# Delta-rule, attention and mixture-of-experts network forward pass for 256 tokens

A Trainium2 kernel in Tile, and a series of changes to it. Each change is traced through the code, then its result is given.

Weights stream from HBM into `raw` tiles, `split` cuts them into F32R high and low parts, and TensorE accumulates three products per weight chunk in PSUM banks. For the delta rule, `pre` builds masked, decayed key products, their transposes `PT` and the compact 16×16 diagonal blocks `Cd`, and `diag` solves those blocks by forward substitution into `Yc`. `inverse` spreads `Yc` into a block-diagonal `Y` and doubles the block size through b = 16, 32, 64, using products through `Z` and the transposed copy `Yt`. In this part PSUM is split into the tags `mm` (2 banks), `s` (3) and `g` (3), and Tile derives every wait and slot reuse from the accesses to the tiles. Attention, feed-forward and expert stages follow with the same weight streaming.

## The inputs

The reference program's inputs, by name, type and shape:

~~~text
x: float32 [1, 256, 1024]
meta_tokens: float32 [16, 1024]
pre_mix_norm: float32 [1, 1024]
w_in: float32 [1, 1024, 8280]
conv_w: float32 [1, 4, 3072]
a_log: float32 [1, 8]
dt_bias: float32 [1, 8]
gdn_norm: float32 [1, 128]
w_branch_gdn: float32 [1, 1024, 1024]
w_branch_dsa: float32 [1, 1024, 1024]
w_out: float32 [1, 1024, 1024]
post_mix_norm: float32 [1, 1024]
pre_mlp_norm: float32 [1, 1024]
w_up: float32 [1, 1024, 4096]
w_down: float32 [1, 4096, 1024]
post_mlp_norm: float32 [1, 1024]
mem_2: float32 [1, 256, 1024]
positions_2: int32 [1, 256]
w_in_a_2: float32 [1, 1024, 2560]
conv_a_2: float32 [1, 3, 768]
w_q_b_2: float32 [1, 1024, 1024]
w_kv_shared_2: float32 [1024, 1536]
w_mem_kv_2: float32 [2, 1024, 512]
w_o_2: float32 [2, 1024, 1024]
ln1_g_2: float32 [2, 1024]
ln1_b_2: float32 [2, 1024]
ln2_g_2: float32 [2, 1024]
ln2_b_2: float32 [2, 1024]
w_gu_dense_2: float32 [1, 1024, 5632]
w_down_dense_2: float32 [1, 2816, 1024]
w_router_2: float32 [1, 1024, 8]
w_gu_moe_2: float32 [1, 8, 1024, 5632]
w_down_moe_2: float32 [1, 8, 2816, 1024]
~~~

## The kernel

This version passes the check below. Parts that the changes do not touch are left out, as marked.

~~~python
import math
from contextlib import ExitStack
import numpy as np
import concourse.bass as bass
import concourse.tile as tile
from concourse import mybir
F32 = mybir.dt.float32
F32R = mybir.dt.float32r
I32 = mybir.dt.int32
U32 = mybir.dt.uint32
AF = mybir.ActivationFunctionType
ALU = mybir.AluOpType
AX = mybir.AxisListType
PSUM = bass.MemoryType.PSUM
D = 1024
T = 272
NM = 16
EPS = 1e-6
LN_EPS = 1e-5
ALPHA = float(4 ** 0.25)
CH = 2048
NRAW, NHL, NLATE, NT = 3, 3, 4, 5
BLK = ((0, 16), (16, 128), (144, 128))
def _cols(spec):
    out, o = {}, 0
    for name, n in spec:
        out[name] = slice(o, o + n)
        o += n
    return out, o
CST, NCST = _cols([
    ("ident", 128), ("u", 128), ("ones", 128), ("m16", 128), ("d16", 16),
    ("nm16", 128), ("bu", 128),
    ("sel", 31), ("mhead", 8), ("r16", 128), ("iota1", 128), ("us", 128), ("before", 64), ("mpair", 2),
])
def _consts():
    c = np.zeros((128, NCST), np.float32)
    i = np.arange(128)
    r, q = i[:, None], i[None, :]
    def put(name, m):
        c[:, CST[name]] = m
    def off(b):
        return -((r // (2 * b) == q // (2 * b)) & (r // b < q // b)).astype(np.float32)
    put("ident", r == q)
    put("u", r <= q)
    put("us", r < q)
    put("ones", np.ones((128, 128)))
    put("m16", r // 16 == q // 16)
    put("d16", r % 16 == np.arange(16)[None, :])
    put("nm16", off(16))
    put("bu", (r // 16 == q // 16) & (r <= q))
    s = np.zeros((128, 31))
    s[:, 15] = 1
    put("sel", s)
    put("mhead", r // 16 == np.arange(8)[None, :])
    put("r16", (r == q % 16) & (r < 16))
    put("iota1", np.broadcast_to(q + 1, (128, 128)))
    put("before", np.broadcast_to((np.arange(64) % 8 < np.arange(64) // 8)[None], (128, 64)))
    h = (np.isin(i // 8, (1, 5)) | (i >= 80)).astype(np.float32)
    put("mpair", np.stack([1 - h, h], 1))
    return c
def _rope():
    pos = np.arange(T, dtype=np.float32)
    def tab(dim):
        half = dim // 2
        inv = (np.float32(10000.0) ** (-np.arange(0, dim, 2, dtype=np.float32) / np.float32(dim))).astype(np.float32)
        row = np.arange(128) % dim
        ang = (pos[None, :] * inv[row % half][:, None]).astype(np.float32)
        sign = np.where(row < half, 1.0, -1.0)[:, None]
        return np.cos(ang.astype(np.float64)), np.sin(ang.astype(np.float64)) * sign
    a, b = tab(128)
    c, d = tab(64)
    return np.stack([a, b, c, d], 1).astype(np.float32)
ROWS, NROWS = _cols([("a_log", 8), ("dt_bias", 8), ("gdn", 128), ("post_mix", D), ("post_mlp", D)])
FM, NFM = _cols([("pre_mix", 8), ("pre_mlp", 8)])
def build(tc, a, out):
# ... lines 76 to 78 left out
    def nm(s):
        uid[0] += 1
        return f"{s}_{uid[0]}"
    def pool(name, bufs=1, space=None, st=es, side=None):
        kw = dict(name=name, bufs=bufs, reuse_waits="tile")
        if side is not None:
            kw["side"] = side
        if space is not None:
            kw["space"] = space
        return st.enter_context(tc.tile_pool(**kw))
# ... lines 89 to 91 left out
    def ring(kind, n, **kw):
        x = (pool(nm(kind), n, **kw), [count[0]] * n)
        rings[kind].append(x)
        kw["st"].callback(rings[kind].remove, x)
    def slot(kind):
        p, taken = min(rings[kind], key=lambda x: x[1][0])
        count[0] += 1
        taken.append(count[0])
        taken.pop(0)
        return p
# ... lines 102 to 104 left out
    def new_psum():
        psx[0] = es.enter_context(ExitStack())
        psx[1] = pool("ps", 1, PSUM, st=psx[0])
    new_psum()
    mm = nc.tensor.matmul
    def bank(tag, bufs):
        return psx[1].tile([128, 512], F32, tag=tag, name=nm(tag), bufs=bufs)
    def load(ap):
        r = slot("raw").tile([128, CH], F32, tag="raw", name=nm("raw"))
        n = ap.shape[-1]
        nc.sync.dma_start(r[:, :n], ap.to_broadcast([128, n]) if ap.shape[0] == 1 else ap)
        return r
    def split(src):
        n = src.shape[-1]
        p = slot("hl")
        h = p.tile([128, CH // 2], F32R, tag="wh", name=nm("wh"))[:, :n]
        l = p.tile([128, CH // 2], F32R, tag="wl", name=nm("wl"))[:, :n]
        nc.scalar.copy(h, src)
        nc.vector.tensor_sub(l, src, h.bitcast(F32))
        return h, l
    def wtiles(dram, n0, n1):
        i = n0
        while i < n1:
            c = i // 2
            w = min(2 * c + 2, n1) - 2 * c
            r = load(dram[c][:, : w * 1024])
            for j in range(i - 2 * c, w):
                h, l = split(r[:, j * 1024:(j + 1) * 1024])
                yield i, h.rearrange("p (k c) -> p k c", k=8), l.rearrange("p (k c) -> p k c", k=8)
                i += 1
    def wprod(dram, n0, n1, xh, xl, ts):
        for i, h, l in wtiles(dram, n0, n1):
            o = bank("mm", 2)
            wmm(o[:, :ts.stop - ts.start], h, l, xh, xl, ts)
            yield i, o
    def wmm(o, h, l, xh, xl, ts):
        for k in range(8):
            mm(o, h[:, k], xh[:, k, ts], start=k == 0, stop=False)
            mm(o, h[:, k], xl[:, k, ts], start=False, stop=False)
            mm(o, l[:, k], xh[:, k, ts], start=False, stop=k == 7)
    def xmm(o, xh, xl, h, l, first, last):
        mm(o, xh, h, start=first, stop=False)
        mm(o, xl, h, start=False, stop=False)
        mm(o, xh, l, start=False, stop=last)
    cst = cp.tile([128, NCST], F32, name="cst")
    def C(name):
        return cst[:, CST[name]]
    ident = C("ident")
    def tr(o, i, k=128):
        nc.tensor.transpose(o, i, ident[:k, :k])
    smp = pool("small", 3)
    def small(shape, tag, bufs=None, dt=F32):
        kw = {} if bufs is None else dict(bufs=bufs)
        return smp.tile(shape, dt, tag=tag, name=nm(tag), **kw)
    epst = {}
    def eps(v):
        if v not in epst:
            epst[v] = cp.tile([128, 1], F32, name=nm("eps"))
            nc.gpsimd.memset(epst[v], v)
        return epst[v]
    def rsqrt(dst, src, mul, add):
        w = small([128] + list(src.shape)[1:], f"rw{src.free_size()}")[:src.shape[0]]
        nc.scalar.activation(w, src, AF.Sqrt, scale=float(mul), bias=eps(add)[:src.shape[0]])
        nc.vector.reciprocal(dst, w)
    def warm(f, after):
        w = small([1, 1], "warm")
        nc.scalar.activation(w, after, f, scale=0.0, bias=eps(EPS)[:1])
    b1 = es.enter_context(ExitStack())
    xp = pool("x1", 1, st=b1)
    fm = cp.tile([128, NFM], F32, name="fm")
    cw = xp.tile([128, 24, 4], F32, name="cw")
    rows = xp.tile([128, 144], F32, name="rows")
    xTH = xp.tile([128, 8, T], F32R, name="xTH", tag="xTH")
    xTL = xp.tile([128, 8, T], F32R, name="xTL", tag="xTL")
    with ExitStack() as st:
        p = pool("pre", 2, st=st)
        x0 = p.tile([128, 3, D], F32, name="x0", bufs=1)
# ... lines 182 to 186 left out
        xn = p.tile([128, 3, D], F32, name="xn", bufs=1)
# ... lines 188 to 190 left out
        for b in (1, 2, 0):
            n = BLK[b][1]
            junk = p.tile([128, D], F32, tag="junk", name=nm("junk"))
# ... lines 194 to 201 left out
            else:
                nc.scalar.mul(xn[:n, b], x0[:n, b], rs[:n])
        for k in range(8):
            o = bank("s", 3)
            for b, (c0, n) in enumerate(BLK):
                tr(o[:, c0:c0 + n], xn[:n, b, k * 128:(k + 1) * 128], n)
            g = fm[:, FM["pre_mix"]][:, k:k + 1]
            nc.scalar.activation(xTH[:, k], o[:, :T], AF.Copy, scale=g)
            nc.vector.scalar_tensor_tensor(xTL[:, k], o[:, :T], g, xTH[:, k].bitcast(F32), ALU.mult, ALU.subtract)
    gst = b1.enter_context(ExitStack())
    ydp = pool("yd", 3, st=gst)
    ydH = ydp.tile([128, 8, 256], F32R, tag="yd", name="ydH")
    ydL = ydp.tile([128, 8, 256], F32R, tag="yd", name="ydL")
    gp = pool("g1", 1, st=gst)
    kT = gp.tile([128, 8, T], F32, name="kT")
    qT = gp.tile([128, 8, T], F32, name="qT")
    vtok = gp.tile([128, 2, 8, 128], F32, name="vtok")
    vm = gp.tile([128, 8, NM], F32, name="vm")
    S = gp.tile([128, 8, 128], F32, name="S")
    sm = gp.tile([128, 3, 24], F32, name="sm")
# ... lines 222 to 225 left out
    av = dp.tile([128, 3, 256], F32, name="av")
    rope = dp.tile([128, 4, T], F32, name="rope")
# ... lines 228 to 244 left out
    ikz = dp.tile([128, 2, T], F32, name="ikz")
    nc.gpsimd.memset(ikz, 0.0)
    akT = dp.tile([128, 2, T], F32, name="akT")
    iqT = dp.tile([128, 4, 256], F32, name="iqT")
    aqT = dp.tile([128, 8, 256], F32, name="aqT")
    wi = dp.tile([128, 2, 8], F32, name="wi")
    nc.vector.tensor_scalar_mul(wi, sm[:, 1:3, 16:24], float(512 ** -0.5))
    def rotate(o, n, tab, half, dst):
        cos = rope[:, tab, T - n:]
        sin = rope[:, tab + 1, T - n:]
        rt = dw.tile([128, T], F32, tag="rt", name=nm("rt"))
        ct = dw.tile([128, T], F32, tag="ct", name=nm("ct"))
# ... lines 257 to 277 left out
    for b in range(2):
        nk = 144 + 128 * b
        qs = slice(b * 128, b * 128 + 128)
        sc = dw.tile([128, T], F32, tag="sc", name=nm("sc"))
        for h in range(8):
# ... lines 283 to 286 left out
            else:
                rl = dw.tile([128, T], F32, tag="rl", name=nm("rl"))
# ... lines 289 to 295 left out
        bias = dw.tile([128, T], F32, tag="bias", name=nm("bias"))
        nc.vector.tensor_scalar(bias[:, :nk], sc[:, :nk], -2e38, -1e30, ALU.is_gt, ALU.mult)
        nc.gpsimd.affine_select(bias[:, :nk], bias[:, :nk], [[-1, nk]], ALU.is_ge, -1e30, 16 + 128 * b, 1)
        for kv in range(2):
            pr = dw.tile([128, 4, T], F32, tag="pr", name=nm("pr"))
# ... lines 301 to 316 left out
            for j, (c0, n) in enumerate(kb):
# ... lines 318 to 320 left out
                pt = dw.tile([128, 512], F32, tag=f"pt{j}", name=nm("pt"), bufs=1)
# ... lines 322 to 329 left out
            o3 = o.rearrange("p (i q) -> p i q", i=4)
            nc.scalar.copy(ydH[:, kv * 4:kv * 4 + 4, qs], o3)
            nc.vector.tensor_sub(ydL[:, kv * 4:kv * 4 + 4, qs], o3, ydH[:, kv * 4:kv * 4 + 4, qs].bitcast(F32))
    ssq = bank("g", 3)
    def conv(o, ci, dst):
        acc = cvp.tile([128, T], F32, tag="acc", name=nm("acc"))
        th = cvp.tile([128, T], F32, tag="th", name=nm("th"))
        nc.scalar.activation(acc, o[:, :T], AF.Copy, scale=cw[:, ci, 3:4])
        for s in (1, 2, 3):
            nc.vector.scalar_tensor_tensor(acc[:, s:], o[:, :T - s], cw[:, ci, 3 - s:4 - s], acc[:, s:], ALU.mult, ALU.add)
        nc.scalar.activation(th, acc, AF.Tanh)
        nc.vector.scalar_tensor_tensor(dst, th, 1.0, acc, ALU.add, ALU.mult)
    after = []
    for i, h, l in wtiles(a["w_wf"], 15, 39):
# ... lines 344 to 349 left out
        if g < 2:
            dst = (kT, qT)[g][:, hd]
            conv(o, (8 + hd, hd)[g], dst)
            sq = cvp.tile([128, T], F32, tag="sq", name=nm("sq"), bufs=4)
            nc.scalar.activation(sq, dst, AF.Square)
            after.append(lambda i=i, sq=sq: mm(ssq[:16, :T], C("sel")[:, 15 - i:31 - i], sq, start=i == 0, stop=i == 15))
        else:
            vt = cvp.tile([128, T], F32, tag="sq", name=nm("vt"), bufs=4)
            conv(o, 16 + hd, vt)
            nc.vector.tensor_copy(vm[:, hd], vt[:, 0:16])
            def vtr(hd=hd, vt=vt):
                o2 = bank("s", 3)
                for b in range(2):
                    tr(o2[:, b * 128:(b + 1) * 128], vt[:, 16 + b * 128:144 + b * 128])
                nc.scalar.copy(vtok[:, :, hd, :], o2[:, :256].rearrange("p (b c) -> p b c", b=2))
            after.append(vtr)
    for f in after:
# ... lines 367 to 369 left out
    ss3 = gs.tile([128, 3, 16], F32, name="ss3")
# ... lines 371 to 374 left out
    for b, (c0, n) in enumerate(BLK):
        tr(o[:n, b * 16:(b + 1) * 16], ssr[:16, c0:c0 + n], 16)
        nc.vector.tensor_copy(ss3[:n, b], o[:n, b * 16:(b + 1) * 16])
    r3 = gs.tile([128, 3, 16], F32, name="r3")
    rsqrt(r3, ss3, 1.0, EPS)
    beta = gs.tile([128, 3, 8], F32, name="beta")
    gg = gs.tile([128, 3, 8], F32, name="gg")
# ... lines 382 to 384 left out
    ea = small([128, 8], "ea")
    nc.scalar.activation(t1, sm[:, :, 0:8], AF.Exp, scale=-1.0)
    nc.vector.tensor_scalar_add(t1, t1, 1.0)
    nc.vector.reciprocal(beta, t1)
    nc.scalar.activation(ea, rows[:, 0:8], AF.Exp)
    nc.vector.tensor_add(t2, sm[:, :, 8:16], rows[:, 8:16].unsqueeze(1).to_broadcast([128, 3, 8]))
    nc.scalar.activation(t3, t2, AF.Abs)
    nc.scalar.activation(t3, t3, AF.Exp, scale=-1.0)
    nc.scalar.activation(t3, t3, AF.Ln, bias=1.0)
    nc.vector.scalar_tensor_tensor(t3, t2, 0.0, t3, ALU.max, ALU.add)
    nc.vector.scalar_tensor_tensor(gg, t3, -1.0, ea.unsqueeze(1).to_broadcast([128, 3, 8]), ALU.mult, ALU.mult)
    pk = small([128, 24], "pk", 1)
    nc.vector.tensor_copy(pk[:16, 0:8], beta[:16, 0])
# ... lines 398 to 401 left out
    pk2 = small([128, 3, 8], "pk2", 1)
    nc.vector.tensor_mul(pk2, o[:, 0:24].rearrange("p (a b) -> p a b", a=3), C("mhead").unsqueeze(1).to_broadcast([128, 3, 8]))
    mcol = gs.tile([128, 3], F32, name="mcol")
    nc.vector.tensor_reduce(mcol, pk2, AX.X, ALU.add)
    o = bank("s", 3)
    o2 = bank("s", 3)
    for b in (1, 2):
        mm(o[:, (b - 1) * 8:b * 8], C("u"), gg[:, b], start=True, stop=True)
        mm(o2[:, (b - 1) * 8:b * 8], C("ones"), gg[:, b], start=True, stop=True)
    mm(o[:, 16:17], C("bu"), mcol[:, 1:2], start=True, stop=True)
    mm(o2[:, 16:24], C("ones")[:16], gg[:16, 0], start=True, stop=True)
    gc = gs.tile([128, 17], F32, name="gc")
    ngc = gs.tile([128, 17], F32, name="ngc")
    gl = gs.tile([128, 24], F32, name="gl")
# ... lines 416 to 418 left out
    egl = gs.tile([128, 8], F32, name="egl")
# ... lines 420 to 422 left out
    glm = small([128, 1], "glm", 1)
    nc.vector.tensor_reduce(glm, pk3, AX.X, ALU.add)
    rk = gs.tile([128, 17], F32, name="rk")
    bt = gs.tile([128, 17], F32, name="bt")
    ssk = gs.tile([128, 17], F32, name="ssk")
# ... lines 428 to 432 left out
    rki = gs.tile([128, 17], F32, name="rki")
    nc.vector.reciprocal(rki, rk)
    sP = gs.tile([128, 17], F32, name="sP")
    vs = gs.tile([128, 17], F32, name="vs")
    vt_ = gs.tile([128, 17], F32, name="vt_")
# ... lines 438 to 446 left out
    def gt(n, tag, bufs):
        if n == 1:
            return gw.tile([128, 1, 128], F32, tag="one", name=nm(tag), bufs=5)
        return gw.tile([128, n, 128], F32, tag=tag, name=nm(tag), bufs=bufs)
    def tmp(n):
        return gt(n, "t", NT)
    def bc(ap, n):
        return ap.unsqueeze(1).to_broadcast([128, n, 128])
    def v3(ap, n):
        return ap[:, :n * 128].rearrange("p (a b) -> p a b", a=n)
    Zs = [gs.tile([128, 4, 128], F32, name=nm("Z")) for _ in range(2)]
    zn = [0]
    for z in Zs:
        nc.gpsimd.memset(z, 0.0)
    def gbank():
        return bank("g", 3)
    NP = 17
    Cd = gs.tile([128, NP, 16], F32, name="Cd")
    Yc = gs.tile([128, NP, 16], F32, name="Yc")
    def pre(n, p0, kap, qap, gcol, U, col):
        leading = qap is None
        o = gbank()
        for i in range(n):
            mm(o[:, i * 128:(i + 1) * 128], gcol(i).to_broadcast([128, 128]), U, start=True, stop=True)
        dt = tmp(n)
        for i in range(n):
            nc.vector.tensor_scalar(dt[:, i], o[:, i * 128:(i + 1) * 128], ngc[:, col + i:col + i + 1], 0.0, ALU.add, ALU.min)
        nc.scalar.activation(dt, dt, AF.Exp)
        if leading:
            nc.vector.tensor_mul(dt, dt, bc(U, n))
        else:
            nc.gpsimd.affine_select(dt, dt, [[0, n], [1, 128]], ALU.is_ge, 0.0, 0, -1)
        eg = None
        if not leading:
            eg = tmp(n)
            nc.scalar.activation(eg, v3(o, n), AF.Exp)
        o = gbank()
        for i in range(n):
            mm(o[:, i * 128:(i + 1) * 128], kap(i), kap(i), start=True, stop=True)
        P = tmp(n)
        for i in range(n):
            nc.vector.scalar_tensor_tensor(P[:, i], o[:, i * 128:(i + 1) * 128], sP[:, col + i:col + i + 1], dt[:, i], ALU.mult, ALU.mult)
        at = None
        if not leading:
            o = gbank()
            for i in range(n):
                mm(o[:, i * 128:(i + 1) * 128], kap(i), qap(i), start=True, stop=True)
            at = gt(n, "at", 4)
            for i in range(n):
                nc.vector.scalar_tensor_tensor(at[:, i], o[:, i * 128:(i + 1) * 128], rk[:, col + i:col + i + 1], dt[:, i], ALU.mult, ALU.mult)
        o = gbank()
        for i in range(n):
            tr(o[:, i * 128:(i + 1) * 128], P[:, i])
        PT = gt(n, "PT", 4)
        nc.scalar.copy(PT, v3(o, n))
        x = tmp(n)
        nc.vector.tensor_mul(x, PT, bc(C("m16"), n))
        nc.vector.tensor_reduce(Cd[:, p0:p0 + n], x.rearrange("p i (b j) -> p i j b", j=16), AX.X, ALU.add)
        return PT, at, eg
    def diag():
        d = C("d16").unsqueeze(1).to_broadcast([128, NP, 16])
        nc.gpsimd.tensor_copy(Yc, d)
        nc.vector.scalar_tensor_tensor(Cd, d, 1.0, Cd, ALU.subtract, ALU.mult)
        nc.vector.tensor_add(Cd, Cd, d)
        for q in range(1, 16):
            r = small([128, NP, 16], "dr", 2)[:, :, :q + 1]
            nc.scalar.activation(r, Cd[:, :, :q + 1], AF.Copy, scale=C("d16")[:, q:q + 1])
            o = gbank()[:, :NP * (q + 1)].rearrange("p (i j) -> p i j", j=q + 1)
            mm(o, C("m16"), r, start=True, stop=True)
            t = small([128, NP, 16], "dg", 1)[:, :, :q + 1]
            nc.vector.tensor_mul(t, o, Yc[:, :, :q + 1])
            nc.vector.tensor_reduce(Yc[:, :, q], t, AX.X, ALU.add)
    def blocks(n, p0):
        Y = gt(n, "Y", 3)
        m = C("m16").rearrange("p (b j) -> p b j", j=16).unsqueeze(1).to_broadcast([128, n, 8, 16])
        nc.vector.tensor_mul(Y.rearrange("p i (b j) -> p i b j", j=16), Yc[:, p0:p0 + n].unsqueeze(2).to_broadcast([128, n, 8, 16]), m)
        return Y
    def inverse(n, p0, PT):
        Y = blocks(n, p0)
        Yt = gt(n, "Yt", 2)
        def turn(dst, src):
            nc.vector.transpose(dst.rearrange("p i q -> p (i q)"), src.rearrange("p i q -> p (i q)"))
        turn(Yt, Y)
        for b in (16, 32, 64):
            def half(ap, t):
                return ap.rearrange("p i (c t b) -> p i c t b", t=2, b=b)[:, :, :, t]
            def mulh(l, r):
                o = gbank()
                for i in range(n):
                    mm(o[:, i * 64:(i + 1) * 64].rearrange("p (c b) -> p c b", b=b), l[:, i], r[:, i], start=True, stop=True)
                return o[:, :n * 64].rearrange("p (i c b) -> p i c b", i=n, b=b)
            Z = Zs[zn[0] % 2]
            zn[0] += 1
            o = mulh(PT, half(Y, 1))
            nc.scalar.copy(half(Z, 1), o)
            w = mulh(Yt, half(Z, 1))
            if b == 16:
                x = tmp(n)[:, :, :64].rearrange("p i (c b) -> p i c b", b=b)
                mk = C("nm16").rearrange("p (c t b) -> p c t b", t=2, b=b)[:, :, 1].unsqueeze(1).to_broadcast([128, n, 4, b])
                nc.vector.tensor_mul(x, w, mk)
                nc.vector.tensor_add(half(Y, 1), half(Y, 1), x)
                turn(Yt, Y)
                continue
            for c in range(64 // b):
                lo, hi = slice(2 * b * c, 2 * b * c + b), slice(2 * b * c + b, 2 * b * c + 2 * b)
                nc.vector.tensor_scalar_mul(Y[lo, :, hi], w[lo, :, c], -1.0)
                if b == 32:
                    nc.vector.transpose(Yt[hi, :, lo], Y[lo, :, hi])
        return Y
    kml = small([128, 128], "kml", 1)
    nc.vector.tensor_copy(kml.rearrange("p (h t) -> p h t", h=8), kT[:, :, 0:16])
    pre(1, 16, lambda i: kml, None, lambda i: mcol[:, 1:2], C("bu"), 16)
    pres, kts = {}, {}
    for ch in (1, 2):
        c0 = BLK[ch][0]
        tk = slice(c0, c0 + 128)
        for hg in range(2):
# ... lines 564 to 569 left out
            if ch == 1:
                o = bank("s", 3)
                for i in range(4):
                    tr(o[:, i * 128:(i + 1) * 128], kT[:, h0 + i, tk])
                kts[hg] = gt(4, "kt", 2)
                nc.scalar.copy(kts[hg], v3(o, 4))
            nc.gpsimd.tensor_mul(kT[:, hs, tk], kT[:, hs, tk], eg)
            nc.gpsimd.tensor_mul(qT[:, hs, tk], qT[:, hs, tk], eg)
            for i in range(4):
                nc.vector.tensor_scalar_mul(vtok[:, ch - 1, h0 + i], vtok[:, ch - 1, h0 + i], rki[:, col + i:col + i + 1])
    diag()
    Ym = blocks(1, 16)
    o = bank("s", 3)
    tr(o[:, 0:128], vm.rearrange("p h t -> p (h t)"))
    tr(o[:, 128:256], kml)
    rm = small([128, 128], "rm", 1)
    nc.vector.tensor_scalar_mul(rm, o[:, 0:128], rki[:, 16:17])
    ktm = small([128, 128], "ktm", 1)
    nc.scalar.copy(ktm, o[:, 128:256])
    o = bank("s", 3)
    mm(o[:, 0:128], Ym[:, 0], rm, start=True, stop=True)
    vtm = small([128, 128], "vtm", 1)
    nc.vector.tensor_scalar_mul(vtm, o[:, 0:128], vt_[:, 16:17])
    vmx = [tmp(4) for _ in range(2)]
    for h in range(8):
        nc.vector.tensor_scalar_mul(vmx[h // 4][:, h % 4], vtm, C("mhead")[:, h:h + 1])
    for hg in range(2):
        o = bank("s", 3)
        mm(o, ktm, vmx[hg], start=True, stop=True)
        nc.scalar.copy(S[:, hg * 4:hg * 4 + 4], v3(o, 4))
    for ch in (1, 2):
        c0 = BLK[ch][0]
        tk = slice(c0, c0 + 128)
        Xs = [inverse(4, (ch - 1) * 8 + hg * 4, pres[ch, hg][0]) for hg in range(2)]
        for hg in range(2):
# ... lines 605 to 610 left out
            for i in range(4):
                mm(o[:, i * 128:(i + 1) * 128], kT[:, h0 + i, tk], S[:, h0 + i], start=True, stop=True)
            nc.vector.tensor_sub(v, v, v3(o, 4))
            o = bank("s", 3)
            for i in range(4):
                mm(o[:, i * 128:(i + 1) * 128], X[:, i], v[:, i], start=True, stop=True)
            V = tmp(4)
            nc.vector.tensor_mul(V, v3(o, 4), vs[:, col:col + 4].unsqueeze(2).to_broadcast([128, 4, 128]))
            if ch == 1:
                Vt = tmp(4)
                nc.vector.tensor_mul(Vt, v3(o, 4), vt_[:, col:col + 4].unsqueeze(2).to_broadcast([128, 4, 128]))
            o = bank("s", 3)
            for i in range(4):
                mm(o[:, i * 128:(i + 1) * 128], qT[:, h0 + i, tk], S[:, h0 + i], start=True, stop=False)
                mm(o[:, i * 128:(i + 1) * 128], at[:, i], V[:, i], start=False, stop=True)
            nc.scalar.copy(v, v3(o, 4))
            if ch == 1:
                o = bank("s", 3)
                for i in range(4):
                    mm(o[:, i * 128:(i + 1) * 128], kts[hg][:, i], Vt[:, i], start=True, stop=True)
                for i in range(4):
                    nc.vector.scalar_tensor_tensor(S[:, h0 + i], S[:, h0 + i], egl[:, h0 + i:h0 + i + 1], o[:, i * 128:(i + 1) * 128], ALU.mult, ALU.add)
    mid = es.enter_context(ExitStack())
    mp = pool("mid", 1, st=mid, side="right")
    mw = pool("midw", 2, st=mid, side="right")
    db = mp.tile([128, 8, 256], F32, name="db")
    zg = mp.tile([128, 2, 8, 128], F32, name="zg")
    for i, h, l in wtiles(a["w_br"], 0, 8):
        o = bank("mm", 2)
        wmm(o[:, :256], h, l, ydH, ydL, slice(0, 256))
        nc.scalar.copy(db[:, i], o[:, :256])
    for n in range(2):
        os_ = [bank("mm", 2) for _ in range(2)]
# ... lines 644 to 653 left out
        for b in range(2):
            hz = zg[:, b, n * 4:n * 4 + 4].rearrange("p a b -> p (a b)")
            tz = mw.tile([128, 512], F32, tag="tz", name=nm("tz"), bufs=1)
            nc.scalar.mul(hz, os_[b], 0.5)
            nc.scalar.activation(tz, os_[b], AF.Tanh, scale=0.5)
            nc.vector.scalar_tensor_tensor(hz, tz, 1.0, hz, ALU.add, ALU.mult)
            nc.gpsimd.tensor_mul(zg[:, b, n * 4:n * 4 + 4], zg[:, b, n * 4:n * 4 + 4], rows[:, 16:144].unsqueeze(1).to_broadcast([128, 4, 128]))
    ga = ydp.tile([128, 8, 256], F32, tag="yd", name="ga")
    for i, h, l in wtiles(a["w_wf"], 39, 55):
# ... lines 663 to 665 left out
        if i < 8:
            tb = mw.tile([128, 256], F32, tag="tb", name=nm("tb"))
            nc.scalar.activation(tb, o[:, :256], AF.Tanh, scale=0.5)
            nc.vector.scalar_tensor_tensor(db[:, i], tb, 1.0, db[:, i], ALU.add, ALU.mult)
        else:
            nc.scalar.activation(ga[:, i - 8], o[:, :256], AF.Tanh, scale=0.5)
    yTH = ydp.tile([128, 8, 256], F32R, tag="yd", name="yTH")
    yTL = ydp.tile([128, 8, 256], F32R, tag="yd", name="yTL")
    for ch in (1, 2):
        os1 = small([128, 8], "os1")
        for h in range(8):
            jk = mw.tile([128, 128], F32, tag="jk", name=nm("jk"))
# ... lines 678 to 686 left out
        for hg in range(2):
            o = bank("s", 3)
            for i in range(4):
                tr(o[:, i * 128:(i + 1) * 128], vtok[:, ch - 1, hg * 4 + i])
            d = slice((ch - 1) * 128, ch * 128)
            o3 = o.rearrange("p (i q) -> p i q", i=4)
            nc.scalar.copy(yTH[:, hg * 4:hg * 4 + 4, d], o3)
            nc.vector.tensor_sub(yTL[:, hg * 4:hg * 4 + 4, d], o3, yTH[:, hg * 4:hg * 4 + 4, d].bitcast(F32))
    mTH = xp.tile([128, 8, T], F32R, name="mTH", tag="xTH")
    mTL = xp.tile([128, 8, T], F32R, name="mTL", tag="xTL")
    for i, h, l in wtiles(a["w_br"], 8, 16):
# ... lines 698 to 700 left out
        mt = mw.tile([128, 256], F32, tag="tb", name=nm("mt"))
        nc.vector.scalar_tensor_tensor(mt, ga[:, i], 1.0, o[:, :256], ALU.add, ALU.mult)
        nc.gpsimd.tensor_add(mt, mt, db[:, i])
        nc.scalar.activation(mTH[:, i, :256], mt, AF.Copy, scale=0.5)
        nc.vector.scalar_tensor_tensor(mTL[:, i, :256], mt, 0.5, mTH[:, i, :256].bitcast(F32), ALU.mult, ALU.subtract)
    gst.close()
    mid.close()
# ... lines 708 to 710 left out
    x2 = mems.tile([128, 2, D], F32, name="x2")
# ... lines 712 to 716 left out
    for l in (1, 0):
        kvst[l] = es.enter_context(ExitStack())
        mems = pool("memkv", 1, st=kvst[l], side="right")
        Kz[l] = mems.tile([128, 4, 256], F32, name=f"Kz{l}")
        Vp[l] = mems.tile([128, 2, 4, 128], F32, name=f"Vp{l}")
    mst = es.enter_context(ExitStack())
    mpp = pool("memt", 1, st=mst, side="right")
    mem = mpp.tile([128, 2, D], F32, name="mem")
    for b in range(2):
        nc.scalar.dma_start(mem[:, b], a["mem"][b * 128:(b + 1) * 128])
    mmH = mpp.tile([128, 8, 256], F32R, name="mmH")
    mmL = mpp.tile([128, 8, 256], F32R, name="mmL")
# ... lines 729 to 753 left out
    x0 = tp.tile([128, 2, D], F32, name="x0r")
    for b in range(2):
        nc.scalar.dma_start(x0[:, b], a["x"][b * 128:(b + 1) * 128])
    prow = tp.tile([128, 2, D], F32, name="prow")
# ... lines 758 to 760 left out
        def part(b, n, k, h, l, s):
            t = slice(b * 128, b * 128 + 128)
            xmm(acc[b][n], srcH[:, k, t], srcL[:, k, t], h[:, s], l[:, s], k == kgs[0] * 4, k == kgs[1] * 4 + 3)
# ... lines 764 to 780 left out
    def rms_add(acc, b, x, grow, p, r2=None, dst=None):
# ... lines 782 to 784 left out
        for n in range(2):
            c = slice(n * 512, n * 512 + 512)
            jk = p.tile([128, 512], F32, tag="jk", name=nm("jk"))
            nc.scalar.activation(jk, acc[b][n], AF.Square, accum_out=s2[:, n:n + 1])
            t.append(p.tile([128, 512], F32, tag="ra", name=nm("ra"), bufs=4))
# ... lines 790 to 801 left out
    def transposed(x, b, H, L, gain=None, bias=None):
        d = slice(b * 128, b * 128 + 128)
        for g in range(2):
# ... lines 805 to 813 left out
            t = trp[0].tile([128, 4, 128], F32, tag="tg", name=nm("tg"))
# ... lines 815 to 825 left out
    nTH = xp.tile([128, 8, T], F32R, name="nTH", tag="xTH")
    nTL = xp.tile([128, 8, T], F32R, name="nTL", tag="xTL")
# ... lines 828 to 831 left out
    for b in range(2):
        s1 = small([128, 1], "s1")
        jk = tw.tile([128, D], F32, tag="jk2", name=nm("jk"), bufs=1)
        nc.scalar.activation(jk, x0[:, b], AF.Square, accum_out=s1)
        r1 = small([128, 1], "r1")
        r2 = tp.tile([128, 2], F32, name=nm("r2"))
# ... lines 838 to 842 left out
    def ffn_down(acc, todo, last, nf):
        xs = []
        for ap_, c, us in todo:
            r = load(ap_)
            for j in range(2):
                xs.append((2 * c + j, us[j], split(r[:, j * 1024:(j + 1) * 1024])))
        order = [(b, x) for b in range(2) for x in xs] if last else [(b, x) for x in xs for b in range(2)]
        for b, (f, (uh, ul), (h, l)) in order:
            t = slice(b * 128, b * 128 + 128)
            for n in range(2):
                s = slice(n * 512, n * 512 + 512)
                xmm(acc[b][n], uh[:, t], ul[:, t], h[:, s], l[:, s], f == 0, f == nf - 1)
    acc = [[bank("acc", 4) for _ in range(2)] for _ in range(2)]
    NF = 16
    pend = []
    for c in range(NF):
        us = []
        for i, o in wprod(a["w_ffn"], 4 * c, 4 * c + 2, nTH, nTL, slice(0, 256)):
            rl = tw.tile([128, 256], F32, tag="rl", name=nm("rl"))
            u = tw.tile([128, 256], F32, tag="u", name=nm("u"))
            uh = tw.tile([128, 256], F32R, tag="uh", name=nm("uh"), bufs=6)
            ul = tw.tile([128, 256], F32R, tag="ul", name=nm("ul"), bufs=6)
# ... lines 865 to 883 left out
    def pair(tag, p):
        return [p.tile([128, 8, 256], F32R, name=nm(tag + s), tag=tag + s) for s in "hl"]
# ... lines 886 to 892 left out
    mask = ap.tile([128, 128], F32, name="mask")
    nc.gpsimd.memset(mask, 0.0)
    nc.gpsimd.affine_select(mask, mask, [[-1, 128]], ALU.is_ge, -1e30, 0, 1)
    tb2 = ap.tile([128, 2, 256], F32, name="tb2")
    inv = ap.tile([128, 2], F32, name="inv")
    nc.scalar.dma_start(inv, a["inv"])
    cva = lap.tile([128, 6, 3], F32, name="cva")
    nc.scalar.dma_start(cva, a["conv_a"])
    pi_ = lap.tile([128, 256], I32, name="posi")
    nc.scalar.dma_start(pi_, a["positions"].to_broadcast([128, 256]))
    ang = lap.tile([128, 256], F32, name="ang")
    kk = lap.tile([128, 256], F32, name="kk")
# ... lines 905 to 916 left out
    hp = lap.tile([128, 1], F32, name="hp")
# ... lines 918 to 922 left out
    def attention(q, K, V, causal, oH, oL, tag="acc"):
# ... lines 924 to 926 left out
        for b in range(2):
# ... lines 928 to 934 left out
            e = pw.tile([128, 2, 256], F32, tag="ex", name=nm("ex"), bufs=3)
# ... lines 936 to 946 left out
        for i in range(2):
            o = bank("s", 2)
            pt = pw.tile([128, 2, 256], F32, tag="pt", name=nm("pt"), bufs=4)
# ... lines 950 to 972 left out
    def lnorm(acc, b, x, xn):
# ... lines 974 to 982 left out
        for n in range(2):
            c = slice(n * 512, n * 512 + 512)
            nc.vector.tensor_scalar(xn[:, b, c], xn[:, b, c], mv[:, 0:1], r, ALU.subtract, ALU.mult)
    def affine(x, xn, row, scale=1.0):
        gb = load(a["ln"][row:row + 1])
        for n in range(2):
            c = slice(n * 512, n * 512 + 512)
            for b in range(2):
                nc.vector.scalar_tensor_tensor(x[:, b, c], xn[:, b, c], scale, gb[:, c], ALU.mult, ALU.mult)
                nc.vector.scalar_tensor_tensor(x[:, b, c], gb[:, D:][:, c], scale, x[:, b, c], ALU.mult, ALU.add)
    fm2 = ap.tile([128, 6, 8], F32, name="fm2")
# ... lines 994 to 997 left out
    xn = rp.tile([128, 2, D], F32, name="xn", tag="xn")
    wr = ap.tile([128, 64], F32, name="wr")
    nc.scalar.dma_start(wr, a["w_r"])
    qm = pw.tile([128, 2, 256], F32, tag="qm", name="qmA", bufs=1)
    zc = lap.tile([128, 6, 256], F32, name="zc")
    uc = None
    for i, o in wprod(a["w_a"], 0, 20, xH, xL, slice(0, 256)):
# ... lines 1005 to 1010 left out
        elif i < 14:
            t = (i - 2) // 2
            if i % 2 == 0:
                uc = fw.tile([128, 256], F32, tag="uc", name=nm("uc"))
                nc.scalar.copy(uc, o)
            else:
                z = fw.tile([128, 256], F32, tag="z", name=nm("z"))
# ... lines 1018 to 1045 left out
    us = [[fw.tile([128, 256], F32R, tag=tag, name=nm(tag), bufs=6) for tag in ("uh", "ul")] for _ in range(2)]
    for b in range(2):
# ... lines 1048 to 1053 left out
        sg = fw.tile([128, 256], F32, tag="sg", name=nm("sg"))
# ... lines 1055 to 1064 left out
    for c in range(1, 11):
        us = []
        sg = None
        for i, o in wprod(a["w_gud"], 6 * c, 6 * c + 4, xH, xL, slice(0, 256)):
            if i % 2 == 0:
                sg = fw.tile([128, 256], F32, tag="sg", name=nm("sg"))
                nc.scalar.activation(sg, o[:, :256], AF.Silu)
            else:
                uh = fw.tile([128, 256], F32R, tag="uh", name=nm("uh"), bufs=6)
                ul = fw.tile([128, 256], F32R, tag="ul", name=nm("ul"), bufs=6)
# ... lines 1075 to 1095 left out
    Vb = lap.tile([128, 2, 12, 128], F32, name="Vb")
# ... lines 1097 to 1119 left out
    def rotate2(o, dst):
        rt = pw.tile([64, 256], F32, tag="rt2", name=nm("rt"))
        ct = pw.tile([64, 256], F32, tag="ct2", name=nm("ct"))
        nc.scalar.copy(dst[64:], o[64:])
        for r in (0, 32):
            s = 32 - r
            nc.vector.tensor_mul(rt[r:r + 32], o[s:s + 32], tb2[s:s + 32, 1])
        nc.vector.tensor_mul(ct, o[:64], tb2[:64, 0])
        nc.gpsimd.tensor_add(dst[:64], ct, rt)
    qm = pw.tile([128, 2, 256], F32, tag="qm", name="qmB", bufs=1)
    for i, o in wprod(a["w_b"], 0, 14, xH, xL, slice(0, 256)):
# ... lines 1131 to 1140 left out
        if i % 2 == 0:
            if t == 2:
                affine(x2, xn, 1)
            qb = pw.tile([128, 256], F32, tag="qb", name=nm("qb"))
            rotate2(o, qb)
        else:
            kd = pw.tile([128, 256], F32, tag="kd", name=nm("kd"))
            rotate2(o, kd)
            Kb = pw.tile([128, 2, 256], F32, tag="Kb", name=nm("Kb"))
# ... lines 1150 to 1158 left out
    x3H = ep.tile([128, 2, D], F32R, name="x3H")
    x3L = ep.tile([128, 2, D], F32R, name="x3L")
    ge = rp.tile([128, 2, 8], F32, name="ge")
    nc.vector.tensor_copy(ge, fm2[:, 4:6])
    M = rp.tile([128, 2, 8], F32, name="M")
    G = rp.tile([128, 2, 8], F32, name="G")
    pos = rp.tile([128, 2, 8], F32, name="pos")
    lg = rp.tile([128, 2, 8], F32, name="lg")
    st6 = rp.tile([128, 2, 2, 6], F32, name="st6")
    xt = cat.tile([128, 2, 8, 128], F32, name="xt", tag="xh")
# ... lines 1169 to 1207 left out
    def onehot(S, p, e0, e_n):
        for e in range(e_n):
            for b in range(2):
                nc.vector.tensor_scalar(S[:, b, e], C("iota1"), p[:, b, e0 + e:e0 + e + 1], None, ALU.is_equal)
    S_ = ep.tile([128, 2, 2, 128], F32R, name="S_", tag="S", bufs=2)
# ... lines 1213 to 1225 left out
    cnt = rp.tile([128, 1], F32, name="cnt")
    nc.vector.tensor_reduce(cnt, o[:, 0:8], AX.X, ALU.max)
    cnti = rp.tile([128, 1], I32, name="cnti")
# ... lines 1229 to 1231 left out
    def slots(ST, S, e_n):
        for e in range(e_n):
            o = bank("t", 2)
            for b in range(2):
                tr(o[:, b * 128:b * 128 + 128], S[:, b, e].bitcast(F32))
            nc.scalar.copy(ST[:, e], o[:, :256])
    def gather(xeH, xeL, S, e_n):
        w = e_n * 128
        for k in range(8):
# ... lines 1241 to 1246 left out
            t = ew.tile([128, 256], F32, tag="eg", name=nm("eg"))
# ... lines 1248 to 1254 left out
    def expert(wap, xeH, xeL, c0, ST, gate, rest=None, final=False):
        y = [bank("y", 2) for _ in range(2)]
        def up(j):
# ... lines 1258 to 1266 left out
            g = ew.tile([128, 256], F32, tag="eg", name=nm("eg"))
# ... lines 1268 to 1272 left out
            hH = ew.tile([128, 256], F32R, tag="hH", name=nm("hH"))
            hL = ew.tile([128, 256], F32R, tag="hL", name=nm("hL"))
# ... lines 1275 to 1277 left out
        def dn(j, hh):
            r = load(wap(3 * j + 2))
            for f in range(2):
                h, l = split(r[:, f * 1024:(f + 1) * 1024])
                fs = slice(f * 128, f * 128 + 128)
                for n in range(2):
                    s = slice(n * 512, n * 512 + 512)
                    xmm(y[n], hh[0][:, fs], hh[1][:, fs], h[:, s], l[:, s], j == 0 and f == 0, j == 10 and f == 1)
# ... lines 1286 to 1296 left out
        for n in range(2):
            yH = ew.tile([128, 512], F32R, tag="yH", name=nm("yH"), bufs=1)
            yL = ew.tile([128, 512], F32R, tag="yL", name=nm("yL"), bufs=1)
# ... lines 1300 to 1309 left out
    for e in range(8):
        if e % 2 == 0:
            xeH = ew.tile([128, 8, 256], F32R, tag="xeH", name=nm("xeH"))
            xeL = ew.tile([128, 8, 256], F32R, tag="xeL", name=nm("xeL"))
            if e:
                S_ = ep.tile([128, 2, 2, 128], F32R, name=nm("S_"), tag="S", bufs=2)
                onehot(S_, pos, e, 2)
            gather(xeH, xeL, S_, 2)
            ST = ep.tile([128, 2, 256], F32R, name=nm("ST"), tag="ST", bufs=2)
            slots(ST, S_, 2)
        def rest(e=e):
            if e == 0:
                affine(x2, xn, 2, ALPHA)
        expert(lambda c, e=e: a["w_moe"][e * 33 + c], xeH, xeL, (e % 2) * 128, ST[:, e % 2], lambda b, e=e: G[:, b, e:e + 1], rest, e == 7)
    many = nc.values_load(cnti[0:1, 0:1], min_val=0, max_val=256)
    with tc.If(many > 128):
        S1 = ep.tile([128, 2, 1, 128], F32R, name="S1")
        ST1 = ep.tile([128, 1, 256], F32R, name="ST1")
        pg = ep.tile([128, 2, 2], F32, name="pg")
        with tc.For_i(0, 8) as e:
# ... lines 1330 to 1334 left out
            xeH = ew.tile([128, 8, 256], F32R, tag="xeH", name=nm("xeH"))
            xeL = ew.tile([128, 8, 256], F32R, tag="xeL", name=nm("xeL"))
# ... lines 1337 to 1341 left out
    gb = rp.tile([128, 2, D], F32, name="gbl", tag="xn")
# ... lines 1343 to 1354 left out
_OFF = dict(zip("gq gk gv gz gb ga aq ak av iq ik iw gta gtb".split(),
                np.cumsum([0, 1024, 1024, 1024, 1024, 8, 8, 1024, 256, 256, 512, 64, 8, 1024]).tolist()))
def _wt(w):
    n = w.shape[1] // 128
    t = w.reshape(8, 128, n, 128).transpose(2, 1, 0, 3).reshape(n, 128, 1024)
    if n % 2:
        t = np.concatenate([t, t[:1]])
    return np.ascontiguousarray(t.reshape(-1, 2, 128, 1024).transpose(0, 2, 1, 3)).reshape(-1, 128, CH)
def _xt(w):
    k, n = w.shape
    t = w.reshape(k // 512, 4, 128, n // 512, 512).transpose(3, 0, 2, 1, 4)
    return np.ascontiguousarray(t).reshape(-1, 128, CH)
def _rt(w):
    return np.ascontiguousarray(w.reshape(-1, 2, 128, D).transpose(0, 2, 1, 3)).reshape(-1, 128, CH)
# ... lines 1369 to 1372 left out
    def fm(v):
        return v.reshape(8, 128).T
    w = i["w_in"][0]
    def c(n, s):
        return w[:, _OFF[n]:_OFF[n] + s]
# ... lines 1378 to 1431 left out
def kernel(**inputs):
    import concourse.bacc as _bacc
    from concourse.bass_utils import run_bass_kernel_spmd as _run
    nc = _bacc.Bacc("TRN2", target_bir_lowering=False, num_devices=1)
    arrays = layout({n: np.asarray(v) for n, v in inputs.items()})
    aps = {n: nc.dram_tensor(n, v.shape, mybir.dt.from_np(v.dtype), kind="ExternalInput").ap() for n, v in arrays.items()}
    out = nc.dram_tensor("out", (256, D), F32, kind="ExternalOutput").ap()
    with tile.TileContext(nc) as tc:
        build(tc, aps, out)
    r = _run(nc, [arrays], core_ids=[0])
    return r.results[0]["out"].reshape(1, 256, D)
~~~

## The check

Each version is built for the chip and then run in the instruction-level simulator with its race detector on. The run must end, and the outputs must be finite and agree with the reference within bounds. A version can fail by a data race (a PSUM bank conflict among them), a semaphore race, a deadlock, NaN or inf, wrong values, a read of memory that it has not written, or a refusal by the build. The simulator fills memory that was never written with NaN and refuses most reads of bytes that still belong to an earlier tile. Tile gives a tile its slot at its first write; tiles of one tag take their slots in the order in which the code first writes them, while other ready work may be reordered; a deadlock over slots is found when the kernel is built.

## Change 1, to the kernel above

This one passes the check and is taken as given; a later change starts from it.

~~~diff
--- before.py
+++ after.py
@@ -29,7 +29,7 @@
     return out, o
 CST, NCST = _cols([
     ("ident", 128), ("u", 128), ("ones", 128), ("m16", 128), ("d16", 16),
-    ("nm16", 128), ("bu", 128),
+    ("nm16", 128), ("nm16t", 128), ("bu", 128),
     ("sel", 31), ("mhead", 8), ("r16", 128), ("iota1", 128), ("us", 128), ("before", 64), ("mpair", 2),
 ])
 def _consts():
~~~

## Change 2, on top of change 1

~~~diff
--- before.py
+++ after.py
@@ -47,6 +47,7 @@
     put("m16", r // 16 == q // 16)
     put("d16", r % 16 == np.arange(16)[None, :])
     put("nm16", off(16))
+    put("nm16t", off(16).T)
     put("bu", (r // 16 == q // 16) & (r <= q))
     s = np.zeros((128, 31))
     s[:, 15] = 1
@@ -524,9 +525,10 @@
     def inverse(n, p0, PT):
         Y = blocks(n, p0)
         Yt = gt(n, "Yt", 2)
-        def turn(dst, src):
-            nc.vector.transpose(dst.rearrange("p i q -> p (i q)"), src.rearrange("p i q -> p (i q)"))
-        turn(Yt, Y)
+        o = gbank()
+        for i in range(n):
+            tr(o[:, i * 128:(i + 1) * 128], Y[:, i])
+        nc.scalar.copy(Yt, v3(o, n))
         for b in (16, 32, 64):
             def half(ap, t):
                 return ap.rearrange("p i (c t b) -> p i c t b", t=2, b=b)[:, :, :, t]
@@ -540,18 +542,19 @@
             o = mulh(PT, half(Y, 1))
             nc.scalar.copy(half(Z, 1), o)
             w = mulh(Yt, half(Z, 1))
-            if b == 16:
-                x = tmp(n)[:, :, :64].rearrange("p i (c b) -> p i c b", b=b)
-                mk = C("nm16").rearrange("p (c t b) -> p c t b", t=2, b=b)[:, :, 1].unsqueeze(1).to_broadcast([128, n, 4, b])
-                nc.vector.tensor_mul(x, w, mk)
-                nc.vector.tensor_add(half(Y, 1), half(Y, 1), x)
-                turn(Yt, Y)
-                continue
-            for c in range(64 // b):
-                lo, hi = slice(2 * b * c, 2 * b * c + b), slice(2 * b * c + b, 2 * b * c + 2 * b)
-                nc.vector.tensor_scalar_mul(Y[lo, :, hi], w[lo, :, c], -1.0)
-                if b == 32:
-                    nc.vector.transpose(Yt[hi, :, lo], Y[lo, :, hi])
+            wt = mulh(Z, half(Yt, 0)) if b < 64 else None
+            if b < 32:
+                for o, y, t, m in ((w, Y, 1, f"nm{b}"), (wt, Yt, 0, f"nm{b}t")):
+                    x = tmp(n)[:, :, :64].rearrange("p i (c b) -> p i c b", b=b)
+                    mk = C(m).rearrange("p (c t b) -> p c t b", t=2, b=b)[:, :, t].unsqueeze(1).to_broadcast([128, n, 64 // b, b])
+                    nc.vector.tensor_mul(x, o, mk)
+                    nc.vector.tensor_add(half(y, t), half(y, t), x)
+            else:
+                for c in range(64 // b):
+                    lo, hi = slice(2 * b * c, 2 * b * c + b), slice(2 * b * c + b, 2 * b * c + 2 * b)
+                    nc.vector.tensor_scalar_mul(Y[lo, :, hi], w[lo, :, c], -1.0)
+                    if wt is not None:
+                        nc.scalar.mul(Yt[hi, :, lo], wt[hi, :, c], -1.0)
         return Y
     kml = small([128, 128], "kml", 1)
     nc.vector.tensor_copy(kml.rearrange("p (h t) -> p h t", h=8), kT[:, :, 0:16])
~~~

The change fills `nm16t`, builds the first `Yt` with TensorE transposes, and updates `Yt` from a second product `wt` of `Z` and `Yt`. Two things are to be checked: whether columns of `Z` outside the half just written reach only rows of `wt` that are masked or unread, and whether the three `g` banks suffice while `w` and `wt` are both live.

`mulh(Z, half(Yt, 0))` passes all of `Z[:, i]` as the stationary operand, so column m of `Z` feeds only row m of `wt`. `nc.scalar.copy(half(Z, 1), o)` fills the odd b-blocks; even columns hold the memset zeros or finite products of earlier steps. At b = 16 `off(16).T` is -1 only where an odd row block meets the even column block of the same 32, so even rows are multiplied by 0. At b = 32 only `wt[hi, :, c]` is read. On those rows `wt` is Yt[hi,hi]·PT[hi,lo]·Yt[lo,lo], whose negative is the transpose of the block put into `Y`.

The four transposes fill one `g` bank, 4·128 = 512 columns, released by the copy to `Yt`. A step then takes `o`, `w` and, below b = 64, `wt`. `w` needs `Yt` and `Z`, so the transpose bank and `o` have been read before `wt` or the next `o` needs a slot. With `w` and `wt` live, one bank of three remains for the next `o`. Each bank's readers precede the write that reuses it.

Verdict: it passes the check.

Result: the version passed the check.

## Change 3, on top of change 2

~~~diff
--- before.py
+++ after.py
@@ -47,7 +47,6 @@
     put("m16", r // 16 == q // 16)
     put("d16", r % 16 == np.arange(16)[None, :])
     put("nm16", off(16))
-    put("nm16t", off(16).T)
     put("bu", (r // 16 == q // 16) & (r <= q))
     s = np.zeros((128, 31))
     s[:, 15] = 1
@@ -507,15 +506,14 @@
     def diag():
         d = C("d16").unsqueeze(1).to_broadcast([128, NP, 16])
         nc.gpsimd.tensor_copy(Yc, d)
-        nc.vector.scalar_tensor_tensor(Cd, d, 1.0, Cd, ALU.subtract, ALU.mult)
-        nc.vector.tensor_add(Cd, Cd, d)
+        nc.vector.tensor_sub(Cd, Cd, d)
         for q in range(1, 16):
             r = small([128, NP, 16], "dr", 2)[:, :, :q + 1]
             nc.scalar.activation(r, Cd[:, :, :q + 1], AF.Copy, scale=C("d16")[:, q:q + 1])
             o = gbank()[:, :NP * (q + 1)].rearrange("p (i j) -> p i j", j=q + 1)
             mm(o, C("m16"), r, start=True, stop=True)
             t = small([128, NP, 16], "dg", 1)[:, :, :q + 1]
-            nc.vector.tensor_mul(t, o, Yc[:, :, :q + 1])
+            nc.vector.scalar_tensor_tensor(t, o, -1.0, Yc[:, :, :q + 1], ALU.mult, ALU.mult)
             nc.vector.tensor_reduce(Yc[:, :, q], t, AX.X, ALU.add)
     def blocks(n, p0):
         Y = gt(n, "Y", 3)
@@ -525,10 +523,9 @@
     def inverse(n, p0, PT):
         Y = blocks(n, p0)
         Yt = gt(n, "Yt", 2)
-        o = gbank()
-        for i in range(n):
-            tr(o[:, i * 128:(i + 1) * 128], Y[:, i])
-        nc.scalar.copy(Yt, v3(o, n))
+        def turn(dst, src):
+            nc.vector.transpose(dst.rearrange("p i q -> p (i q)"), src.rearrange("p i q -> p (i q)"))
+        turn(Yt, Y)
         for b in (16, 32, 64):
             def half(ap, t):
                 return ap.rearrange("p i (c t b) -> p i c t b", t=2, b=b)[:, :, :, t]
~~~

The change drops the `put` of `nm16t`, moves the negation in `diag` from `Cd` to the product, and forms the first `Yt` with `nc.vector.transpose`. Two things are to be checked: whether `C("nm16t")` holds the mask that `inverse` multiplies into the `Yt` update, and whether the diagonal of `Cd` is exactly -1 after `d` is subtracted.

`CST` still lists `nm16t`, and `c = np.zeros((128, NCST), np.float32)` is what fills columns without a `put`. With the `put` gone, `C("nm16t")` is all zeros. At b = 16 `nc.vector.tensor_mul(x, o, mk)` for `Yt` gives zeros, so `half(Yt, 0)` keeps only its 16×16 blocks while `Y` gains its 32-level blocks. At b = 32 `w = mulh(Yt, half(Z, 1))` then lacks the missing block's term, and that goes into `Y[lo, :, hi]`.

The mask on `dt` keeps q - r >= 0, and `bu` has r <= q, so `P` keeps its diagonal: `sP` times k·k times a positive exponential. k·k is a sum of squares, and `sP` is shared by the whole row. After `nc.vector.tensor_sub(Cd, Cd, d)` the diagonal is therefore raw - 1, where -1 is needed. Step q adds -1.0·(raw - 1)·d16 = (1 - raw)·d16, so the unit diagonal of `Yc` is lost for q = 1 to 15.

`diag()` runs before every `inverse`, so this second fault enters first; the zero mask then corrupts further blocks. The recurrence products use a wrong inverse.

Verdict: it gives wrong values.

Result: the version gave wrong values.

~~~text
output 0 (1, 256, 1024): relative error 4.198e-01 (under 2e-2 is asked for); farthest at (0, 20, 8): 1.093186855316162 for -1.4805294275283813
~~~

## Change 4, on top of change 2

~~~diff
--- before.py
+++ after.py
@@ -47,7 +47,6 @@
     put("m16", r // 16 == q // 16)
     put("d16", r % 16 == np.arange(16)[None, :])
     put("nm16", off(16))
-    put("nm16t", off(16).T)
     put("bu", (r // 16 == q // 16) & (r <= q))
     s = np.zeros((128, 31))
     s[:, 15] = 1
@@ -505,18 +504,16 @@
         nc.vector.tensor_reduce(Cd[:, p0:p0 + n], x.rearrange("p i (b j) -> p i j b", j=16), AX.X, ALU.add)
         return PT, at, eg
     def diag():
-        d = C("d16").unsqueeze(1).to_broadcast([128, NP, 16])
-        nc.gpsimd.tensor_copy(Yc, d)
-        nc.vector.scalar_tensor_tensor(Cd, d, 1.0, Cd, ALU.subtract, ALU.mult)
-        nc.vector.tensor_add(Cd, Cd, d)
+        nc.vector.tensor_copy(Yc[:, :, 0], C("d16")[:, 0:1].to_broadcast([128, NP]))
         for q in range(1, 16):
-            r = small([128, NP, 16], "dr", 2)[:, :, :q + 1]
-            nc.scalar.activation(r, Cd[:, :, :q + 1], AF.Copy, scale=C("d16")[:, q:q + 1])
-            o = gbank()[:, :NP * (q + 1)].rearrange("p (i j) -> p i j", j=q + 1)
+            o = gbank()[:, :NP * q].rearrange("p (i j) -> p i j", j=q)
+            r = small([128, NP, 16], "dr", 2)[:, :, :q]
+            nc.scalar.activation(r, Cd[:, :, :q], AF.Copy, scale=C("d16")[:, q:q + 1])
             mm(o, C("m16"), r, start=True, stop=True)
-            t = small([128, NP, 16], "dg", 1)[:, :, :q + 1]
-            nc.vector.tensor_mul(t, o, Yc[:, :, :q + 1])
-            nc.vector.tensor_reduce(Yc[:, :, q], t, AX.X, ALU.add)
+            t = small([128, NP, 16], "dg", 1)
+            nc.gpsimd.tensor_copy(t[:, :, q], C("d16")[:, q:q + 1].to_broadcast([128, NP]))
+            nc.vector.scalar_tensor_tensor(t[:, :, :q], o, -1.0, Yc[:, :, :q], ALU.mult, ALU.mult)
+            nc.vector.tensor_reduce(Yc[:, :, q], t[:, :, :q + 1], AX.X, ALU.add)
     def blocks(n, p0):
         Y = gt(n, "Y", 3)
         m = C("m16").rearrange("p (b j) -> p b j", j=16).unsqueeze(1).to_broadcast([128, n, 8, 16])
~~~

The change drops the `put` of `nm16t` and rewrites `diag` to build `Yc` column by column from raw `Cd`. Two things are to be checked: whether each `Yc` column read in step q was written by an earlier step, and whether the `nm16t` columns of `cst` hold what the b = 16 update of `Yt` in `inverse` needs.

Column 0 of `Yc` is written by the `tensor_copy` before the loop. Step q reads `Yc[:, :, :q]`, whose last column, q-1, came for q > 1 from the `tensor_reduce` of the step before, and Tile orders that write before the read. The sum is column q of `d16` minus the products of the strictly lower entries of `Cd`, so `Yc` is right.

`_consts` starts from `np.zeros((128, NCST), np.float32)`, and no `put` now names `nm16t`, though `CST` still reserves its 128 columns. At b = 16 `inverse` takes the pairs `(w, Y, 1, f"nm{b}")` and `(wt, Yt, 0, f"nm{b}t")`. The first mask is filled, so `Y` gains its block at rows 0–15, columns 16–31, and likewise in every 32. The second is zero, so `x` is zero and `Yt` stays 16-block-diagonal.

At b = 32 `w = mulh(Yt, half(Z, 1))` stands for Y·Z but uses the stale `Yt`. Rows 0–15 and 64–79 lose the contribution of the new block, and `tensor_scalar_mul(Y[lo, :, hi], w[lo, :, c], -1.0)` stores the result. `wt` loses it too and carries it into b = 64. The inverses that multiply `v` have wrong values.

Verdict: it gives wrong values.

Result: the version gave wrong values.

~~~text
output 0 (1, 256, 1024): relative error 9.964e-02 (under 2e-2 is asked for); farthest at (0, 241, 148): -0.234450101852417 for 0.5781459808349609
~~~

## Change 5, on top of change 2

~~~diff
--- before.py
+++ after.py
@@ -505,18 +505,16 @@
         nc.vector.tensor_reduce(Cd[:, p0:p0 + n], x.rearrange("p i (b j) -> p i j b", j=16), AX.X, ALU.add)
         return PT, at, eg
     def diag():
-        d = C("d16").unsqueeze(1).to_broadcast([128, NP, 16])
-        nc.gpsimd.tensor_copy(Yc, d)
-        nc.vector.scalar_tensor_tensor(Cd, d, 1.0, Cd, ALU.subtract, ALU.mult)
-        nc.vector.tensor_add(Cd, Cd, d)
+        nc.vector.tensor_copy(Yc[:, :, 0], C("d16")[:, 0:1].to_broadcast([128, NP]))
         for q in range(1, 16):
-            r = small([128, NP, 16], "dr", 2)[:, :, :q + 1]
-            nc.scalar.activation(r, Cd[:, :, :q + 1], AF.Copy, scale=C("d16")[:, q:q + 1])
-            o = gbank()[:, :NP * (q + 1)].rearrange("p (i j) -> p i j", j=q + 1)
+            o = gbank()[:, :NP * q].rearrange("p (i j) -> p i j", j=q)
+            r = small([128, NP, 16], "dr", 2)[:, :, :q]
+            nc.scalar.activation(r, Cd[:, :, :q], AF.Copy, scale=C("d16")[:, q:q + 1])
             mm(o, C("m16"), r, start=True, stop=True)
-            t = small([128, NP, 16], "dg", 1)[:, :, :q + 1]
-            nc.vector.tensor_mul(t, o, Yc[:, :, :q + 1])
-            nc.vector.tensor_reduce(Yc[:, :, q], t, AX.X, ALU.add)
+            t = small([128, NP, 16], "dg", 1)
+            nc.gpsimd.tensor_copy(t[:, :, q], C("d16")[:, q:q + 1].to_broadcast([128, NP]))
+            nc.vector.scalar_tensor_tensor(t[:, :, :q], o, -1.0, Yc[:, :, :q], ALU.mult, ALU.mult)
+            nc.vector.tensor_reduce(Yc[:, :, q], t[:, :, :q + 1], AX.X, ALU.add)
     def blocks(n, p0):
         Y = gt(n, "Y", 3)
         m = C("m16").rearrange("p (b j) -> p b j", j=16).unsqueeze(1).to_broadcast([128, n, 8, 16])
~~~

The change rewrites `diag` to use unmodified `Cd`, with GpSimd writing column q of `t` and VectorE writing the negated products before the reduction. Two things are to be checked: whether both writes to `t` are complete and cover `t[:, :, :q + 1]` before `tensor_reduce` reads it, and whether omitting the diagonal and upper part of `Cd` leaves the same recurrence for `Yc`.

In step q GpSimd writes `t[:, :, q]` and VectorE writes `t[:, :, :q]`; together these are the q+1 columns of `t[:, :, :q + 1]`. The engines run independently, but both instructions write the tile that `tensor_reduce` reads, so Tile gives the reduction a wait on each. Tag `dg` has one slot: the next step's `t` is first written only after this reduction has released it, so GpSimd cannot overwrite a column still to be summed.

`P` is masked to r <= q before its transpose, so `PT` and `Cd` hold entries at j <= r % 16. The slice `[:, :, :q]` of row q takes j = 0 to q-1, below the diagonal, and nothing above it was ever needed. The version it starts from negated these entries, set the diagonal to 1 and multiplied that 1 by the preset `d16` column. Here -1.0 supplies the sign and `t[:, :, q]` supplies `d16`, so each sum is d16[p, q] - Σ Cd[q, j]·Yc[p, j]. Column 0, written before the loop, has no products. `nm16t` stays filled, and `inverse` receives the same `Yc`.

Verdict: it passes the check.

Result: the version passed the check.

## Change 6, on top of change 2

~~~diff
--- before.py
+++ after.py
@@ -515,7 +515,7 @@
             o = gbank()[:, :NP * (q + 1)].rearrange("p (i j) -> p i j", j=q + 1)
             mm(o, C("m16"), r, start=True, stop=True)
             t = small([128, NP, 16], "dg", 1)[:, :, :q + 1]
-            nc.vector.tensor_mul(t, o, Yc[:, :, :q + 1])
+            nc.vector.scalar_tensor_tensor(t, o, -1.0, Yc[:, :, :q + 1], ALU.mult, ALU.mult)
             nc.vector.tensor_reduce(Yc[:, :, q], t, AX.X, ALU.add)
     def blocks(n, p0):
         Y = gt(n, "Y", 3)
@@ -525,10 +525,9 @@
     def inverse(n, p0, PT):
         Y = blocks(n, p0)
         Yt = gt(n, "Yt", 2)
-        o = gbank()
-        for i in range(n):
-            tr(o[:, i * 128:(i + 1) * 128], Y[:, i])
-        nc.scalar.copy(Yt, v3(o, n))
+        def turn(dst, src):
+            nc.vector.transpose(dst.rearrange("p i q -> p (i q)"), src.rearrange("p i q -> p (i q)"))
+        turn(Yt, Y)
         for b in (16, 32, 64):
             def half(ap, t):
                 return ap.rearrange("p i (c t b) -> p i c t b", t=2, b=b)[:, :, :, t]
~~~

The change multiplies the products in `diag` by -1.0 and forms the first `Yt` in `inverse` with `nc.vector.transpose` instead of TensorE transposes. Two things are to be checked: whether the nonzeros of `Y` lie where 32×32 block transposes give the full transpose, and whether the signs that `Cd` carries, combined with -1.0, give `Yc` the identity term minus the products.

`blocks` multiplies `Yc` by `m16`, which is 1 only where r // 16 == q // 16, so the nonzeros of `Y` lie in 16×16 diagonal blocks, each inside a diagonal 32×32 block. The Trainium skill, "VectorE: DVE Perf Modes", states that the VectorE transpose turns 32×32 blocks independently. Slices of 128 columns start on multiples of 32, so diagonal blocks are turned correctly and zero blocks stay zero. `turn(Yt, Y)` is sound.

In `diag`, `nc.vector.scalar_tensor_tensor(Cd, d, 1.0, Cd, ALU.subtract, ALU.mult)` forms (d - 1)·Cd, and the following add puts 1 on the diagonal. With L the raw entries, row q therefore already holds -L[q, j] and 1. The new -1.0 turns these into +L[q, j]·Yc[p, j] and -d16[p, q].

At q = 1, partition 1 of a block gets -1 where the inverse has 1, and partition 0 gets +L[1, 0] where it has -L[1, 0]. Column 0 of `Yc` keeps its positive sign, so later columns mix signs and are no plain negation. Every `Y` built from `Yc` is wrong.

Verdict: it gives wrong values.

Result: the version gave wrong values.

~~~text
output 0 (1, 256, 1024): relative error 1.385e+00 (under 2e-2 is asked for); farthest at (0, 138, 684): 2.829634666442871 for -3.624295949935913
~~~

## Change 7, to the kernel above

~~~diff
--- before.py
+++ after.py
@@ -514,7 +514,7 @@
             o = gbank()[:, :NP * (q + 1)].rearrange("p (i j) -> p i j", j=q + 1)
             mm(o, C("m16"), r, start=True, stop=True)
             t = small([128, NP, 16], "dg", 1)[:, :, :q + 1]
-            nc.vector.tensor_mul(t, o, Yc[:, :, :q + 1])
+            nc.vector.scalar_tensor_tensor(t, o, -1.0, Yc[:, :, :q + 1], ALU.mult, ALU.mult)
             nc.vector.tensor_reduce(Yc[:, :, q], t, AX.X, ALU.add)
     def blocks(n, p0):
         Y = gt(n, "Y", 3)
~~~

The change replaces the `tensor_mul` in `diag` with a `scalar_tensor_tensor` that also multiplies each product by -1.0. Two things are to be checked: whether the off-diagonal entries of `Cd` enter the loop with the sign that this factor requires, and whether the diagonal entry of `Cd` times -1.0 times the initial `Yc` column adds `d16` with a positive sign.

Before the loop, `nc.vector.scalar_tensor_tensor(Cd, d, 1.0, Cd, ALU.subtract, ALU.mult)` computes (d - 1)·Cd: off the diagonal, where d = 0, this is minus the raw entry L, and on it 0. So row q reaches `o` with -L[q, j] for j < q. The new instruction computes o·(-1.0)·Yc, which is +L[q, j]·Yc[p, j]. Forward substitution subtracts these terms, so the sign was already in `Cd` and is now applied twice.

`nc.vector.tensor_add(Cd, Cd, d)` sets the diagonal to 1, and `nc.gpsimd.tensor_copy(Yc, d)` presets column q to `d16`. The j = q term becomes -1.0·1·d16[p, q], so the identity term enters negative.

At q = 1, `tensor_reduce` stores -1 on partition 1 of each block and +L[1, 0] on partition 0, where 1 and -L[1, 0] belong. Column 0 stays positive, since the loop starts at 1. At q = 2 the term L[2, 0]·Yc[p, 0] has its sign reversed while L[2, 1]·Yc[p, 1] has it reversed twice, so no overall sign undoes the error. `blocks` spreads these columns into `Ym` and every `Y`, and the recurrence multiplies by wrong inverses.

Verdict: it gives wrong values.

Result: the version gave wrong values.

~~~text
output 0 (1, 256, 1024): relative error 1.385e+00 (under 2e-2 is asked for); farthest at (0, 138, 684): 2.82963490486145 for -3.624295949935913
~~~

## Change 8, on top of change 2

~~~diff
--- before.py
+++ after.py
@@ -525,10 +525,9 @@
     def inverse(n, p0, PT):
         Y = blocks(n, p0)
         Yt = gt(n, "Yt", 2)
-        o = gbank()
-        for i in range(n):
-            tr(o[:, i * 128:(i + 1) * 128], Y[:, i])
-        nc.scalar.copy(Yt, v3(o, n))
+        def turn(dst, src):
+            nc.vector.transpose(dst.rearrange("p i q -> p (i q)"), src.rearrange("p i q -> p (i q)"))
+        turn(Yt, Y)
         for b in (16, 32, 64):
             def half(ap, t):
                 return ap.rearrange("p i (c t b) -> p i c t b", t=2, b=b)[:, :, :, t]
~~~

The change forms the first `Yt` in `inverse` with one `nc.vector.transpose` over flattened views instead of TensorE transposes through a `g` bank and a ScalarE copy. Two things are to be checked: whether every nonzero of `Y` at that point lies in a diagonal 32×32 block, and whether the flattened transpose writes all of `Yt` that `mulh` later reads.

`blocks` forms `Y` as `Yc` times `m16`, and `m16` is 1 only for r // 16 == q // 16. Every nonzero thus sits in a 16×16 diagonal block, and two such blocks fit inside each diagonal 32×32 block. The Trainium skill, "VectorE: DVE Perf Modes", says the VectorE transpose turns 32×32 blocks independently. In the flattened view slice i starts at column 128·i, a multiple of 32, so no block spans two slices. The diagonal blocks come out transposed, and the others are zero both ways, which equals the full 128×128 transpose.

Every call uses n = 4, so the view `p (i q)` covers 128 partitions by 512 columns, the whole of `Yt`. `mulh(Yt, half(Z, 1))` reads all 128 columns of each `Yt[:, i]`, and `half(Yt, 0)` reads a part of them; all were written. Tile orders the transpose after the write of `Y` and the matmuls after the transpose. The later updates of `Yt` through `nm16t` and `wt[hi, :, c]` are unchanged, and within `inverse` the three `g` banks now serve only `o`, `w` and `wt`.

Verdict: it passes the check.

Result: the version passed the check.
